# A change to a kernel

A Trainium2 kernel in raw Bass. Each change is traced through the code before it is run; then its result is given, and at the end why.

## The inputs

From the reference program:

~~~python
D_MODEL = 1024
BATCH = 1
SEQ = 1024
DEPTH = 2
DEC_BATCH = 8
DEC_SEQ = 8
PAST_LEN = 8192
PAGE_SIZE = 128
N_BRANCH = 4
D_BRANCH = D_MODEL // N_BRANCH
N_GROUPS = 4
GROUP_DIM = D_BRANCH // N_GROUPS
CONV_A_W = 3
CONV_B_W = 31
POOL_WINDOWS = (2, 4, 8, 16)
POOL_MAX = 16
CHUNK = 128
D_PLE = 256
D_FF = 2816
N_EXPERTS = 8
TOP_K = 2
D_FF_EXPERT = 3584
N_DENSE = (DEPTH + 1) // 2
N_MOE = DEPTH // 2
EPS = 1e-6
OFF_A_H = 0
OFF_A_B = OFF_A_H + D_BRANCH
OFF_A_C = OFF_A_B + D_BRANCH
OFF_CF_A = OFF_A_C + D_BRANCH
OFF_CF_B = OFF_CF_A + D_BRANCH
OFF_POOL = OFF_CF_B + D_BRANCH
OFF_U = OFF_POOL + D_BRANCH
OFF_V = OFF_U + D_BRANCH
OFF_GATE = OFF_V + D_BRANCH
IN_COLS = OFF_GATE + N_BRANCH * D_MODEL
kernel_name = 'gated_conv_pool_sgu_hybrid_step'
~~~

The reference program's inputs, by name, type and shape:

~~~text
x_prompt: float32 [1, 1024, 1024]
x_sample: float32 [8, 8, 1024]
state_conv_a: float32 [2, 8, 2, 256]
state_conv_b: float32 [2, 8, 30, 256]
state_pool: float32 [2, 8, 15, 256]
p_prompt: float32 [2, 1, 1024, 256]
p_sample: float32 [2, 8, 8, 256]
norm_mix_g: float32 [2, 1024]
w_in: float32 [2, 1024, 6144]
conv_a_w: float32 [2, 3, 256]
conv_b_w: float32 [2, 31, 256]
conv_b_bias: float32 [2, 256]
conv_b_ln_g: float32 [2, 256]
conv_b_ln_b: float32 [2, 256]
pool_w: float32 [2, 4, 64, 64]
pool_scale: float32 [2, 256]
sgu_ln_g: float32 [2, 256]
sgu_ln_b: float32 [2, 256]
sgu_w: float32 [2, 4, 128, 128]
sgu_b: float32 [2, 4, 128]
w_branch: float32 [2, 4, 256, 1024]
w_out: float32 [2, 1024, 1024]
norm_ffn_g: float32 [2, 1024]
ffn_w_gate: float32 [1, 1024, 2816]
ffn_w_up: float32 [1, 1024, 2816]
ffn_w_down: float32 [1, 2816, 1024]
router_w: float32 [1, 1024, 8]
moe_w_gate: float32 [1, 8, 1024, 3584]
moe_w_up: float32 [1, 8, 1024, 3584]
moe_w_down: float32 [1, 8, 3584, 1024]
norm_ple_g: float32 [2, 1024]
ple_w_gate: float32 [2, 1024, 1024]
ple_w_proj: float32 [2, 256, 1024]
final_norm_g: float32 [1024]
~~~

## The kernel

This version passes the check below. Parts that the changes do not touch are left out, as marked.

~~~python
from contextlib import ExitStack
import concourse.bass as bass
from concourse import mybir
F32 = mybir.dt.float32
F32R = mybir.dt.float32r
I32 = mybir.dt.int32
U32 = mybir.dt.uint32
ALU = mybir.AluOpType
ACT = mybir.ActivationFunctionType
AXX = mybir.AxisListType.X
P = 128
D = 1024
KC = D // P
DEPTH = 2
SEQ = 1024
NSEQ, DSEQ = 8, 8
NTOK = SEQ + NSEQ * DSEQ
NT = -(-NTOK // P)
DB = 256
# ... lines 20 to 23 left out
BLOCKS = ((0, 384), (384, 384), (768, 320))
# ... lines 25 to 30 left out
EXTRA = -(-NTOK // CAP) - 1
PAIRS = 2 * NTOK
SLOTS = NE + PAIRS // CAP
FFN_GROUPS = DFF // 256
MOE_GROUPS = DFE // 256
XBLK = ((0, 128), (128, 128), (256, CAP - 256))
SIZES = tuple(range(232, CAP + 1, 8))
LIST = SLOTS + 2
# ... lines 39 to 45 stand in the diff
        self.sem, self.n, self.terms = sem, 0, []
    def next(self):
        self.n += 1
        return self.sem
# ... lines 50 to 52 left out
    def at(self, n, mul=1, div=1):
        v = n // div * mul
        for reg, per in self.terms:
            assert per % div == 0
            v = v + reg * (per // div * mul)
        return v
    def before(self, back, mul=1):
        if self.n - back <= 0:
            assert not self.terms, "a wait in a loop against a value that may be zero"
# ... lines 62 to 69 left out
    def do(self, ins, sig=None):
        sig = sig or self.own
        ins.then_inc(sig.next(), 1)
        self.last = (sig, sig.n)
        return self.last
    def sync(self, mark=None):
        sig, n = mark or self.last
        self.eng.wait_ge(sig.sem, sig.at(n))
# ... lines 78 to 81 left out
def leave(counts, starts, per, times):
    for c, n0 in zip(counts, starts):
        assert c.n - n0 == per[c], (c.sem, c.n - n0, per[c])
        c.terms.pop()
        c.n = n0 + times * per[c]
def leave_items(counts, starts, per, reg):
    for c, n0 in zip(counts, starts):
        assert c.n - n0 == per[c], (c.sem, c.n - n0, per[c])
# ... lines 90 to 92 left out
def build(nc, A, O):
# ... lines 94 to 97 left out
    def at(name, shape, dt, off):
        return nc.alloc_sbuf_tensor_at(name, list(shape), dt, offset=off)
    def sb(name, shape, dt=F32):
# ... lines 101 to 103 left out
        off = place[0]
# ... lines 105 to 107 left out
    XHI = sb("XHI", [P, KC, NTOK], F32R)
    XLO = sb("XLO", [P, KC, NTOK], F32R)
# ... lines 110 to 114 left out
    RSTD = sb("RSTD", [P, NTOK])
    T = [sb(f"T{i}", [P, 384]) for i in range(4)]
    IDF = sb("IDF", [P, P])
    IDR = sb("IDR", [P, P], F32R)
    TRIL = sb("TRIL", [P, P])
    ONES = sb("ONES", [P, P])
    PAR = sb("PAR", [P, 4 * 38 + 7 * KC])
    RTOK = sb("RTOK", [P, NT])
# ... lines 123 to 126 left out
    PH = place[0]
    END = nc.sbuf_usable_end
    XHF, XLF = XHI[:].bitcast(F32), XLO[:].bitcast(F32)
# ... lines 130 to 161 left out
    SQS = at("SQS", [P, NTOK], F32, PH + 69632)
# ... lines 163 to 165 left out
    halves_at = lambda name, low, high: tuple(at(name + x, [P, 2, NTOK], F32R, off) for x, off in (("HI", high), ("LO", low)))
# ... lines 167 to 170 left out
    assert AR2 + 4 * NTOK * 4 <= PH + 72896
    OUTST = at("OUTST", [120, DB], F32, PH + 78080)
    PBD = at("PBD", [P, 2, P], F32, PH + 78080 + 1024)
    assert PH + 78080 + 2048 <= END, (PH, END)
    ACC = at("ACC", [P, KC, NTOK], F32, PH)
    HHI = [at(f"HHI{i}", [P, 2, NTOK], F32R, PH + 34816 + 17408 * i) for i in range(2)]
    HLO = [at(f"HLO{i}", [P, 2, NTOK], F32R, PH + 34816 + 17408 * i + 8704) for i in range(2)]
    GS = at("GS", [P, 2, NTOK], F32, PH + 69632)
# ... lines 179 to 185 stand in the diff
        size = 4
        for s in shape[1:]:
            size *= s
        t = at(name, shape, dt, o[0])
# ... lines 190 to 211 left out
    TW = mo("TW", [P, 2, NT])
# ... lines 213 to 222 left out
    SLI = at("SLI", [1, SLOTS], F32, lo + up(24 * NJ) + up(16 * SLOTS))
    XF = at("XF", [P, KC, NTOK], F32, PH + 16384)
    LGT = at("LGT", [NE, NTOK], F32, PH + 51200)
    RWH = at("RWH", [P, KC, NE], F32R, PH + 12288 + 1024)
# ... lines 227 to 233 stand in the diff
    PS = es.enter_context(nc.psum_tensor("PS", [P, 8, 512], F32))
    S = {n: sem(n) for n in (
        "raw_ready0", "raw_ready1", "folded", "hi_ready", "lo_ready", "pw_ready0", "pw_ready1", "pw_hi", "pw_lo",
# ... lines 237 to 245 stand in the diff
    item_kinds = [("col", None)] * 2 + [("col", None), ("col", None), ("row", None)] * (MOE_GROUPS - 1) + [("row", None)]
    T_MOE = 24 + 4 + len(ffn_l) + 4 + 24 + 4
    gain = lambda norm: PAR[:, 152 + norm * KC:152 + (norm + 1) * KC]
    par = lambda l, c, r: PAR[:, (l * 2 + c) * 38 + r:(l * 2 + c) * 38 + r + 1]
# ... lines 250 to 255 left out
        t0, n = BLOCKS[j]
# ... lines 257 to 266 left out
    def tokens(j):
        return min(P, NTOK - j * P)
# ... lines 269 to 276 left out
    Q_FFN = 3 * KC + 6 + 12 + 48 + 18 + 48 + 6 + 48 + 48 + 24
    Q_LAST_DOWN = Q_FFN + 12 + 36 * (FFN_GROUPS - 1)
# ... lines 279 to 281 left out
    MERGE_EARLY = (AR2 - (PH + 34816)) // (NTOK * 4)
    W_MOE = W_MIX1 + 3 * KC + KC + 3 * KC
    def ffn_schedule(n, loops):
        steps = list(groups(n))
# ... lines 286 to 296 stand in the diff
        tile = Count()
        def load(src):
            if tile.n >= RAW:
                sp.wait_ge(S["lo_ready"], lo_value(tile))
            s = tile.n % RAW
            k = src.shape[1]
            sp.dma_start(WRAW[s][:].rearrange("p (k n) -> p k n", k=k), src).then_inc(S[f"raw_ready{s}"], 16)
# ... lines 304 to 309 left out
        def cols(w, c0, n=DB):
            return w.rearrange("(k p) n -> p k n", p=P)[:, :, bass.ds(c0, n)]
        def load_x(block):
            t0, m = BLOCKS[block]
            for j in range(t0 // P, -(-(t0 + m) // P)):
                n = tokens(j)
                src = A["x_prompt"][0, j * P:(j + 1) * P, :] if j < NT - 1 else A["x_sample"].rearrange("s t d -> (s t) d")
                sp.dma_start(XIN[0:n, j, :], src).then_inc(S[f"x_loaded{block}"], 16)
        load_x(0)
        load_x(1)
        for l in range(DEPTH):
            w_in = A["w_in"][l]
            def gate_project(br):
                for j in range(4):
                    load(cols(w_in, OFF_GATE + br * D + j * DB))
# ... lines 325 to 358 left out
            else:
                sp.wait_ge(S["items_ready"], 1)
                extras = sp.value_load(ITEMS[0:1, L_NUM:L_NUM + 1], min_val=0, max_val=SLOTS - NE)
                n_items = extras + NE
# ... lines 363 to 366 left out
                with sp.Fori(0, SLOTS) as it:
                    with sp.If(it < n_items):
# ... lines 369 to 379 left out
                        with sp.Fori(0, MOE_LOOP) as i:
# ... lines 381 to 383 left out
                        leave([tile], st2, {tile: 6}, MOE_LOOP)
                        for s in tail:
                            step(*s)
# ... lines 387 to 399 stand in the diff
        tile = Count()
        kp = [0]
        g.memset(IDF[:], 0.0).then_inc(S["pool_own"], 1)
        g.memset(TRIL[:], 1.0).then_inc(S["pool_own"], 1)
        g.wait_ge(S["pool_own"], 2)
        g.affine_select(out=IDF[:], in_=IDF[:], compare_op=ALU.not_equal, fill=1.0, base=0, pattern=[[-1, P]],
# ... lines 406 to 410 left out
        for l in range(DEPTH):
            for r, n, src in ((R_CB, 31, A["conv_b_w"][l]), (R_CA, 3, A["conv_a_w"][l]), (R_BIAS, 1, A["conv_b_bias"][l:l + 1]),
                              (R_LG, 1, A["conv_b_ln_g"][l:l + 1]), (R_LB, 1, A["conv_b_ln_b"][l:l + 1]), (R_PS, 1, A["pool_scale"][l:l + 1])):
                g.dma_start(PRS[r:r + n, l, :], src).then_inc(S["par_loaded"], 16)
# ... lines 415 to 432 left out
        def fold():
            kind, norm = kinds[kp[0]]
            kp[0] += 1
            if norm is not None:
                s = tile.n % RAW
                g.wait_ge(S["par_ready"], 1)
                g.wait_ge(S[f"raw_ready{s}"], tile.at(tile.n, 16, 2) + 16)
                w = WRAW[s][:].rearrange("p (k n) -> p k n", k=KC)
                g.tensor_tensor(w, w, gain(norm).unsqueeze(2).to_broadcast([P, KC, DB]), ALU.mult).then_inc(S["folded"], 1)
# ... lines 442 to 456 left out
        for d in range(KC):
            for j, (t0, n) in enumerate(BLOCKS):
                w = W_LAST_DOWN + 3 * d + j
                g.wait_ge(S["split_hi"], w + 1)
# ... lines 461 to 473 left out
        g.wait_ge(S["phase_clear"], 1)
        g.dma_start(RW[:], A["router_w"][0].rearrange("(k p) e -> p k e", p=P)).then_inc(S["rw_loaded"], 16)
# ... lines 476 to 479 left out
        for j in range(NT):
# ... lines 481 to 483 left out
            g.wait_ge(S["rows_ready"], j + 1)
# ... lines 485 to 487 left out
        assert NT % 3 == 0
# ... lines 489 to 491 left out
        g.wait_ge(S["items_ready"], 1)
        extras = g.value_load(ITEMS[0:1, L_NUM:L_NUM + 1], min_val=0, max_val=SLOTS - NE)
        n_items = extras + NE
# ... lines 495 to 500 stand in the diff
                g.wait_ge(S["xg_used"], it + 1)
                spacer(g)
                for j, (r0, n) in enumerate(XBLK):
                    g.dma_start(XG[0:n, j, :], XS[bass.ds(row + r0, n), :]).then_inc(S["xg_ready"], 16)
        tile.terms.append((n_items, len(item_kinds)))
        fold(), fold()
        g.wait_ge(S["ys_out"], n_items * 48 + 48)
        spacer(g)
        for j in range(NT):
            n = tokens(j)
            if j >= GATHERS:
                g.wait_ge(S["gather_used"], j - GATHERS + 1)
            for k in range(2):
                g.indirect_dma_start(YG[j % GATHERS][k][0:n, :], None, YS[0:PAIRS, :],
                                     bass.IndirectOffsetOnAxis(ap=POSI[0:n, k, j:j + 1], axis=0)).then_inc(S[f"gathered{j % GATHERS}"], 16)
# ... lines 516 to 518 left out
    def _(pe):
        unit, q, m, pw = Count(), Count(S["mm_done"]), Count(S["misc_done"]), Count()
        split = Count()
        def use(n=1):
            pe.wait_ge(S["lo_ready"], unit.at(unit.n + n))
        def open_bank():
            wait(pe, S["evicted"], q.before(BANKS - 1))
            return q.n % BANKS
        def misc_bank():
            wait(pe, S["misc_free"], m.before(1))
            if m.terms:
                spacer(pe)
            return 6 + m.n % 2
        def product(bank, n, slot, hi, lo, splits=None):
            for k in range(KC):
                if splits is not None:
                    pe.wait_ge(S["split_done"], splits(k))
# ... lines 536 to 540 left out
        def blocks_of(HI, LO, splits=None, between=()):
            slot = unit.n % HL
            for j, (t0, n) in enumerate(BLOCKS):
                b = open_bank()
                product(b, n, slot, lambda k: HI[:, k, t0:t0 + n], lambda k: LO[:, k, t0:t0 + n],
                        (lambda k: splits(j, k)) if splits else None).then_inc(q.next(), 1)
                if j < len(between):
                    between[j]()
        def column_unit(HI, LO, splits=None, between=()):
# ... lines 550 to 559 left out
        def stats():
            pe.wait_ge(S["sq_ready"], sq.take())
            token_sums(SQS)
        def spread():
            pe.wait_ge(S["diag_ready"], diag.take())
            for j, (t0, n) in enumerate(BLOCKS):
                b = misc_bank()
                pe.matmul(PS[:, b, 0:n], ONES[:], T[j][:, 0:n], start=True, stop=True).then_inc(m.next(), 1)
        sq, diag = Count(), Count()
        def gate_project(ready, count, Y, splits=None, between=()):
            def branch(t0, n):
                b = open_bank()
                wh, wl = PWH[pw.n % 2], PWL[pw.n % 2]
                for k in range(2):
                    pe.matmul(PS[:, b, 0:n], wh[:, k, :], Y[0][:, k, t0:t0 + n], start=(k == 0), stop=False)
                    pe.matmul(PS[:, b, 0:n], wh[:, k, :], Y[1][:, k, t0:t0 + n], start=False, stop=False)
                    ins = pe.matmul(PS[:, b, 0:n], wl[:, k, :], Y[0][:, k, t0:t0 + n], start=False, stop=(k == 1))
                ins.then_inc(q.next(), 1)
            for d in range(KC):
                use()
                slot = unit.n % HL
                if d == 0:
                    blocks_of(XHI, XLO, splits, between)
                    pe.wait_ge(S[ready], count)
                    pe.wait_ge(S["pw_lo"], pw.n + 1)
                    for t0, n in BLOCKS:
                        branch(t0, n)
                else:
                    for t0, n in BLOCKS:
                        b = open_bank()
                        product(b, n, slot, lambda k: XHI[:, k, t0:t0 + n], lambda k: XLO[:, k, t0:t0 + n]).then_inc(q.next(), 1)
                        if t0 == 0:
                            pe.wait_ge(S["pw_lo"], pw.n + 1)
                        branch(t0, n)
                unit.n += 1
                pw.n += 1
# ... lines 596 to 609 left out
        def states_out(buf, tmp, pad):
            rows = NSEQ * pad
            lots = -(-rows // 120)
            pe.wait_ge(S["tok_ready"], so.take())
# ... lines 614 to 623 left out
        def down(hi, lo, blocks, after=lambda d: None):
# ... lines 625 to 637 left out
        pe.wait_ge(S["nrs_loaded"], 16 * 7)
        b = misc_bank()
        pe.transpose(PS[:, b, 0:7 * KC], NRS[:], IDF[0:7 * KC, 0:7 * KC]).then_inc(m.next(), 1)
        for block, (t0, n) in enumerate(BLOCKS):
            tiles = range(t0 // P, -(-(t0 + n) // P))
            pe.wait_ge(S[f"x_loaded{block}"], 16 * len(tiles))
            for c in range(KC):
                b = open_bank()
                for j in tiles:
                    w = tokens(j)
                    ins = pe.transpose(PS[:, b, j * P - t0:j * P - t0 + w], XIN[0:w, j, c * P:(c + 1) * P], IDF[0:w, 0:w])
                ins.then_inc(q.next(), 1)
            if block == 1:
                pe.wait_ge(S["par_loaded"], 16 * 12)
                b = misc_bank()
                for l in range(DEPTH):
                    for c in range(2):
# ... lines 655 to 660 stand in the diff
            else:
                use()
                slot = unit.n % HL
                for j, (t0, n) in enumerate(BLOCKS):
                    pe.wait_ge(S["evicted"], KC * (j + 1))
                    b = open_bank()
                    product(b, n, slot, lambda k: XHI[:, k, t0:t0 + n], lambda k: XLO[:, k, t0:t0 + n]).then_inc(q.next(), 1)
# ... lines 668 to 741 left out
            if l == 0:
                hs = Count()
# ... lines 744 to 766 left out
            else:
# ... lines 768 to 803 left out
                hs = Count()
# ... lines 805 to 856 left out
                with pe.Fori(0, SLOTS - NE) as it:
                    with pe.If(it < extras):
# ... lines 859 to 863 left out
                        pe.wait_ge(S["split_done"], hs.take(KC))
# ... lines 865 to 874 left out
                with nc.body("item_begin", valid_engines=[pe.engine]):
# ... lines 876 to 896 left out
                    splits = hs.n
# ... lines 898 to 934 left out
                        aligned_gap(f"gap_{rows}")
                nc.switch_bb("items_end")
                leave(cs, st, per, NE)
# ... lines 938 to 971 stand in the diff
            n = tokens(j)
            for h in range(2):
                b = misc_bank() if h else open_bank()
                spacer(pe)
                for k in range(4):
                    ins = pe.transpose(PS[0:n, b, k * P:(k + 1) * P], XNEW[:, 4 * h + k, j * P:j * P + n], IDF[:])
                ins.then_inc((m if h else q).next(), 1)
    @block.scalar
    def _(act):
        halves, q, m = Count(S["hi_ready"]), Count(), Count()
        fold, req, split = Count(), Count(S["act_done"]), Count(S["split_hi"])
        kp = [0, kinds]
        def convert(misc=False):
            kind, norm = kp[1][kp[0] // 2]
# ... lines 986 to 993 left out
            if misc:
                act.wait_ge(S["misc_done"], m.at(m.n))
            elif q.n:
                act.wait_ge(S["mm_done"], q.at(q.n))
            act.activation(WHI[halves.n % HL][:], raw_view(tile % RAW, half, kind), ACT.Copy).then_inc(halves.next(), 1)
# ... lines 999 to 1001 left out
        def split_x(src, dst, n, added=None):
# ... lines 1003 to 1006 left out
            act.activation(T[2 + split.n % 2][:, 0:n], src, ACT.Square).then_inc(split.next(), 1)
        def norm_sqrt(count=D):
            serve(lambda: act.activation(RTOK[:], RTOK[:], ACT.Sqrt, bias=EPSC[:], scale=1.0 / count))
        def load_pw(w, u):
            if q.n:
                act.wait_ge(S["mm_done"], q.at(q.n))
                if q.terms:
                    act.sem_inc(S["spacer"], 1)
# ... lines 1015 to 1017 left out
        def split_pw():
            act.wait_ge(S[f"pw_ready{pw.n % 2}"], 16 * (pw.n // 2 + 1))
            act.activation(PWH[pw.n % 2][:], PWR[pw.n % 2][:], ACT.Copy).then_inc(S["pw_hi"], 1)
            pw.n += 1
        pw_loads, pw = Count(), Count()
        def split_branch(Y, parts):
            for c in range(2):
                serve(lambda: act.activation(parts[0][:, c, :], Y[:, c, :], ACT.Copy))
# ... lines 1026 to 1028 left out
        def sigmoid_steps(w, following, after=lambda d: None):
# ... lines 1030 to 1047 left out
        def states_out_act(sample, prompt, pad, lots):
            for h in range(lots + 1):
                act.wait_ge(S["stage_full"], so.take())
# ... lines 1051 to 1054 left out
        for j in range(7):
            src = (A["norm_mix_g"][j % 2] if j < 2 else A["norm_ffn_g"][j % 2] if j < 4 else A["norm_ple_g"][j % 2] if j < 6
                   else A["final_norm_g"])
            act.dma_start(NRS[j * KC:(j + 1) * KC, :], src.rearrange("(k p) -> k p", p=P)).then_inc(S["nrs_loaded"], 16)
        for t0, n in BLOCKS:
# ... lines 1060 to 1067 left out
        for block, (t0, n) in enumerate(BLOCKS):
            tiles = range(t0 // P, -(-(t0 + n) // P))
# ... lines 1070 to 1075 left out
        for l in range(DEPTH):
# ... lines 1077 to 1174 left out
            else:
                for j in range(NT):
# ... lines 1177 to 1181 left out
                    for h in range(2):
                        act.wait_ge(S["mm_done"], q.n + 1)
                        src = PS[0:n, q.n % BANKS, :]
                        act.activation(YT[j % 3][0:n, h * 512:h * 512 + 512], src, ACT.Copy, scale=RTOK[0:n, j:j + 1]).then_inc(S["evicted"], 1)
                        q.n += 1
                    act.wait_ge(S["evicted"], q.n)
                    act.sem_inc(S["rows_ready"], 1)
# ... lines 1189 to 1192 left out
                n_items = extras + NE
                cs = [halves, q, m, req, split]
                per = {halves: 2 * len(item_kinds), q: 12 * MOE_GROUPS, m: 14, req: 2 * MOE_GROUPS, split: KC + 2 * MOE_GROUPS}
                main, kp_main = kinds, kp[0]
# ... lines 1197 to 1199 left out
                def prepare(k):
                    act.wait_ge(S["misc_done"], m.at(m.n + 1))
                    act.sem_inc(S["spacer"], 1)
                    act.activation(XSH[:, k, :], PS[:, 6 + m.n % 2, 0:CAP], ACT.Copy, scale=gain(3)[:, k:k + 1]).then_inc(split.next(), 1)
                    m.n += 1
                def item_out(number, row):
                    act.wait_ge(S["ys_out"], number * 48)
                    for j, (r0, n) in enumerate(XBLK):
                        act.wait_ge(S["ys_full"], number * 3 + (j + 1))
                        act.dma_start(YS[bass.ds(row + r0, n), :], YT[j][0:n, :]).then_inc(S["ys_out"], 16)
                def step(kind, g, conv, between=lambda: None):
                    if kind == "GU":
# ... lines 1212 to 1215 left out
                        for f in range(2):
# ... lines 1217 to 1219 left out
                            act.activation(EHI[g % 2][:, f, :], T[split.n % 2][:, 0:CAP], ACT.Copy).then_inc(split.next(), 1)
# ... lines 1221 to 1243 left out
                with act.Fori(0, NE) as e:
# ... lines 1245 to 1248 left out
                    def conv():
                        ahead = kp[0] - 2 * len(item_kinds)
                        if ahead >= 0:
                            with act.If(e > NE - 2):
                                act.wait_ge(S["folded"], fold.at(fold.n + 1 + ahead // 2))
                                act.sem_inc(S["spacer"], 1)
# ... lines 1255 to 1261 left out
                    step(*late, conv, between=lambda: half(0))
                    step(*last, conv, between=lambda: half(1))
                leave(cs, st, per, NE)
                row = act.value_load(ITEMS[0:1, bass.ds(n_items + L_ROW, 1)], min_val=0, max_val=PAIRS)
                item_out(n_items, row)
# ... lines 1267 to 1295 stand in the diff
            for d in range(KC):
                if d < KC - 1:
                    load_pw(A["ple_w_proj"][l], d + 1)
# ... lines 1299 to 1302 left out
                def squares(t0, n):
                    act.wait_ge(S["split_req"], split.at(split.n + 1))
                    x = XNEW[:, d, t0:t0 + n]
                    act.activation(T[2 + split.n % 2][:, 0:n], x, ACT.Square).then_inc(split.next(), 1)
                    if l == 1:
                        act.wait_ge(S["split_hi"], split.at(split.n))
                        act.sem_inc(S["spacer"], 1)
                        act.activation(x, x, ACT.Copy, scale=gain(6)[:, d:d + 1]).then_inc(S["xnew_ready"], 1)
# ... lines 1311 to 1320 left out
            if l == 0:
                for t0, n in BLOCKS:
                    for d in range(KC):
                        act.wait_ge(S["split_req"], split.at(split.n + 1))
                        act.activation(XHI[:, d, t0:t0 + n], XNEW[:, d, t0:t0 + n], ACT.Copy).then_inc(split.next(), 1)
# ... lines 1326 to 1328 left out
        for j in range(NT):
            n = tokens(j)
            if j >= OUTS:
                act.wait_ge(S[f"outputs{j % OUTS}"], 16 * (j // OUTS))
            act.wait_ge(S["misc_done"], m.at(m.n + 1))
            act.sem_inc(S["spacer"], 1)
            act.activation(YOUT[j % OUTS][0:n, 512:D], PS[0:n, 6 + m.n % 2, :], ACT.Copy, scale=RTOK[0:n, j:j + 1]).then_inc(S["misc_free"], 1)
            m.n += 1
            act.wait_ge(S["misc_free"], m.at(m.n))
            act.wait_ge(S["y_full"], j + 1)
            dst = O["y_p"][0, j * P:(j + 1) * P, :] if j < NT - 1 else O["y_s"].rearrange("s t d -> (s t) d")
            act.sem_inc(S["spacer"], 1)
            act.dma_start(dst, YOUT[j % OUTS][0:n, :]).then_inc(S[f"outputs{j % OUTS}"], 16)
        for i in range(OUTS):
            act.wait_ge(S[f"outputs{i}"], 16 * len(range(i, NT, OUTS)))
        act.wait_ge(S["stage_out"], 16 * 7 * DEPTH)
        act.wait_ge(S["v_out"], 32 * DEPTH)
    @block.vector
    def _(dve):
        v = Engine(dve, S["dve_own"])
        conv, q, m = Count(S["lo_ready"]), Count(S["evicted"]), Count(S["misc_free"])
        req, split = Count(S["act_req"]), Count(S["split_done"])
        sreq = Count(S["split_req"])
        kp = [0, kinds]
        def convert():
            kind, norm = kp[1][kp[0] // 2]
# ... lines 1355 to 1358 left out
        def main_ready():
            dve.wait_ge(S["mm_done"], q.at(q.n + 1))
            return PS[:, q.n % BANKS, :]
        def misc_ready():
            dve.wait_ge(S["misc_done"], m.at(m.n + 1))
            return PS[:, 6 + m.n % 2, :]
        pending = []
        def finish_x():
            if not pending:
                return
            d, j, src, n_req, low, add = pending.pop()
            t0, n = BLOCKS[j]
            dve.wait_ge(S["split_hi"], sreq.at(n_req))
# ... lines 1372 to 1376 left out
            sq = T[2 + (n_req - 1) % 2][:, 0:n]
            if d == 0:
                v.do(dve.tensor_copy(SQS[:, t0:t0 + n], sq), split)
            else:
                v.do(dve.tensor_tensor(SQS[:, t0:t0 + n], SQS[:, t0:t0 + n], sq, ALU.add), split)
            v.sync()
        def split_x(d, j, src, low=True, add=True):
            dve.sem_inc(sreq.next(), 1)
            finish_x()
            pending.append((d, j, src, sreq.n, low, add))
        def norm_tokens():
            ps = misc_ready()
            v.do(dve.tensor_copy(RTOK[:, 0:NT - 1], ps[:, 0:NT - 1]))
            v.do(dve.tensor_copy(RTOK[0:64, NT - 1:NT], ps[0:64, NT - 1:NT]), m)
            request()
            v.do(dve.reciprocal(RTOK[:], RTOK[:]))
            v.sync()
        def diagonals():
            for j, (t0, n) in enumerate(BLOCKS):
                whole = n // P
                dst = T[j][:, 0:whole * P].rearrange("p (j t) -> p j t", t=P)
                c0 = t0 // P
                v.do(dve.tensor_tensor(dst, IDF[:].unsqueeze(1).to_broadcast([P, whole, P]),
                                       RTOK[:, c0:c0 + whole].unsqueeze(2).to_broadcast([P, whole, P]), ALU.mult))
# ... lines 1401 to 1404 left out
        def spread_rstd():
            for t0, n in BLOCKS:
                ps = misc_ready()
                v.do(dve.tensor_copy(RSTD[:, t0:t0 + n], ps[:, 0:n]), m)
            v.sync()
        def norm_rows():
            dve.wait_ge(S["row_squares"], NT)
            request()
            v.do(dve.reciprocal(RTOK[:], RTOK[:]))
            v.sync()
        def norm():
            norm_tokens()
            diagonals()
            spread_rstd()
        def request():
            v.sync()
            dve.sem_inc(req.next(), 1)
            dve.wait_ge(S["act_done"], req.at(req.n))
        pw = Count()
        def split_pw():
            dve.wait_ge(S["pw_hi"], pw.n + 1)
            s = pw.n % 2
            v.do(dve.tensor_tensor(PWL[s][:], PWR[s][:], PWH[s][:].bitcast(F32), ALU.subtract))
# ... lines 1428 to 1430 left out
        def split_branch(Y, parts):
            v.sync()
            dve.sem_inc(req.next(), 1)
            dve.sem_inc(req.next(), 1)
            for c in range(2):
                dve.wait_ge(S["act_done"], req.at(req.n - 1 + c))
                v.do(dve.tensor_tensor(parts[1][:, c, :], Y[:, c, :], parts[0][:, c, :].bitcast(F32), ALU.subtract))
            v.sync()
# ... lines 1439 to 1442 left out
        def merge_low(d):
            dve.wait_ge(S["split_hi"], split.at(split.n + 1))
# ... lines 1445 to 1454 left out
        def gate_project(br_first, br_pulls, merge=False):
            def add_branch(d, j, t, served):
                t0, n = BLOCKS[j]
                ps = main_ready()
                dve.wait_ge(S["act_done"], req.at(served))
                dst = MIXED[:, d, t0:t0 + n]
                if br_first:
                    v.do(dve.tensor_tensor(dst, ps[:, 0:n], t, ALU.mult), q)
                    v.sync()
                else:
                    mk = v.do(dve.tensor_tensor(t, ps[:, 0:n], t, ALU.mult), q)
                    v.sync(mk)
                    v.do(dve.tensor_tensor(dst, dst, t, ALU.add))
                    v.sync()
            split_pw()
            for d in range(KC):
                convert()
                if merge and 1 <= d <= MERGE_EARLY:
                    merge_low(d - 1)
                if d == 0:
                    three = [gates(d, j, br_pulls) for j in range(3)]
                for j in range(3):
                    if j == 2 and d < KC - 1:
                        split_pw()
                    add_branch(d, j, *(gates(d, j, br_pulls) if d else three[j]))
                if merge:
                    dve.sem_inc(sreq.next(), 1)
# ... lines 1482 to 1503 left out
        def states_out(buf, tmp, pad, lots):
# ... lines 1505 to 1507 left out
            for h in range(lots + 1):
                n = NSEQ * pad // lots if h < lots else pad
                ps = misc_ready()
                if stage.n:
                    dve.wait_ge(S["stage_out"], 16 * stage.n)
                v.do(dve.tensor_copy(OUTST[0:n, :], ps[0:n, 0:DB]), stage)
# ... lines 1514 to 1519 stand in the diff
        v.do(dve.memset(PBD[:], 0.0))
        for c in range(2):
            for h in range(2):
# ... lines 1523 to 1533 left out
        sqc = Count(S["sq_ready"])
        v.do(dve.memset(RTOK[:], 1.0))
        v.sync()
        dve.sem_inc(S["rtok_clear"], 1)
        ps = misc_ready()
        v.do(dve.tensor_copy(PAR[:, 152:152 + 7 * KC], ps[:, 0:7 * KC]), m)
        v.sync()
        dve.sem_inc(S["par_ready"], 1)
        for j, (t0, n) in enumerate(BLOCKS):
            for c in range(KC):
                ps = main_ready()
                dve.wait_ge(S["split_hi"], sreq.n + 1)
# ... lines 1546 to 1552 left out
        dve.sem_inc(S["split_done"], sreq.n)
# ... lines 1554 to 1556 left out
        for l in range(DEPTH):
            if l:
                for j, (t0, n) in enumerate(BLOCKS):
                    for d in range(KC):
                        dve.wait_ge(S["split_hi"], sreq.at(sreq.n - 3 * KC + j * KC + d + 1))
# ... lines 1562 to 1648 left out
            def conv_b():
                parts = []
# ... lines 1651 to 1847 left out
            else:
                v.do(dve.memset(XG[:], 0.0))
                v.sync()
                dve.sem_inc(S["phase_clear"], 1)
# ... lines 1852 to 1860 left out
                dve.sem_inc(S["tri_ready"], 1)
# ... lines 1862 to 1973 left out
                n_items = extras + NE
# ... lines 1975 to 1984 left out
                def prepare(k):
                    dve.wait_ge(S["split_hi"], split.at(split.n + 1))
# ... lines 1987 to 1995 left out
                def item_out(number, j):
                    r0, n = XBLK[j]
                    if j == 0:
                        dve.wait_ge(S["ys_out"], number * 48)
# ... lines 2000 to 2004 left out
                def step(kind, g, between=lambda d: None):
                    if kind == "GU":
# ... lines 2007 to 2013 left out
                        for f in range(2):
# ... lines 2015 to 2022 left out
                            dve.wait_ge(S["split_hi"], sreq.at(sreq.n))
# ... lines 2024 to 2053 left out
                with dve.Fori(0, NE) as e:
# ... lines 2055 to 2058 left out
                    step(*second, between=lambda u: item_out(place, u) if u < len(XBLK) else None)
                    for s in middle:
                        step(*s)
                    step(*late, between=lambda d: prepare(d // 2) if d % 2 else None)
                    step(*last, between=lambda d: None if d % 2 else prepare(KC // 2 + d // 2))
                leave(cs, st, per, NE)
                kp[0], kp[1] = kp_main + LOOK, kinds
# ... lines 2066 to 2109 stand in the diff
                if not (l == 1 and d >= KC - LOOK):
                    convert()
                def add_gated(j, t, served):
                    t0, n = BLOCKS[j]
                    ps = main_ready()
# ... lines 2115 to 2123 left out
                if d == 0:
                    three = [gates(d, j) for j in range(3)]
                    whole = []
# ... lines 2127 to 2140 left out
            dve.sem_inc(sqc.next(), 1)
# ... lines 2142 to 2146 left out
        for j in range(NT):
            n = tokens(j)
            if j >= OUTS:
                dve.wait_ge(S[f"outputs{j % OUTS}"], 16 * (j // OUTS))
# ... lines 2151 to 2153 left out
            dve.sem_inc(S["y_full"], 1)
# ... lines 2155 to 2178 left out
~~~

## The check

Each version is built for the chip and then run in the instruction-level simulator with its race detector on. The run must end, and the outputs must be finite and agree with the reference within bounds. A version can fail by a data race, a semaphore race, a deadlock, NaN or inf, wrong values, a read of memory that it has not written, or a refusal by the build. The simulator fills memory that was never written with NaN and refuses most reads of bytes that still belong to an earlier tile. The race detector takes semaphore waits and drains, with what follows from them, as order. Queue order serves between TensorE's matmuls and transposes, except in the row-tile case below; on another engine it does not order a compute instruction's write after an earlier compute instruction's read, whatever the distance. It also counts as data races, when nothing orders them, two engines on one PSUM bank and 32-partition quadrant, reads included; two matmuls from different row tiles of one tiling mode into one bank and quadrant; and two Pool instructions in which different Q7 cores both read or both write the same 16 partitions, the cores being counted from each operand's start partition. A wait on an engine's compute instruction covers its earlier compute instructions. Most reads of SBUF or PSUM bytes last written under another tensor's name are refused, padding included.

## Change 1, to the kernel above

~~~diff
--- before.py
+++ after.py
@@ -39,7 +39,7 @@
 L_EXPERT, L_ROW, L_SIZE, L_NUM = (LIST * i for i in range(4))
 RAW, HL, BANKS, LOOK = 2, 4, 6, 3
 OUTS = 6
-GATHERS = 5
+GATHERS = 3
 LEAF = 99
 class Count:
     def __init__(self, sem=None):
@@ -179,7 +179,10 @@
     XNEW = at("XNEW", [P, KC, NTOK], F32, PH)
     PTOK = at("PTOK", [P, NT, DB], F32, PH + 52224)
     PT = at("PT", [P, 2, NTOK], F32, PH + 34816)
-    P_SPLIT = halves_at("PT", PH + 34816, PH + 43520)
+    P_SPLIT = [halves_at("PT", PH + 34816, PH + 43520), halves_at("PTM", PH + 37888, PH + 46592)]
+    PTS = [PT, at("PTM", [P, 2, NTOK], F32, PH + 37888)]
+    PTILE = [at(f"PTILE{j}", [P, DB], F32, off) for j, off in enumerate(
+        [names["RSTD"] + 1024 * i for i in range(4)] + [names["T2"] + 1024 * i for i in range(3)] + [PH + 78080, PH + 79104])]
     YOUT = [at(f"YOUT{i}", [P, D], F32, PH + 34816 + 4096 * i) for i in range(OUTS)]
     o = [PH]
     def mo(name, shape, dt=F32):
@@ -227,7 +230,9 @@
     RWL = at("RWL", [P, KC, NE], F32R, PH + 12288 + 2048)
     TRIS = at("TRIS", [P, P], F32, PH + 12288)
     YG = [[at(f"YG{i}{k}", [P, D], F32, PH + 8192 * i + 4096 * k) for k in range(2)] for i in range(GATHERS)]
-    TC = [at(f"TC{i}", [P, 4, P], F32, PH + 8192 * GATHERS + 2048 * i) for i in range(2)]
+    DG = at("DG", [P, 2, NT, P], F32, PH + 24576)
+    TC = [at(f"TC{i}", [P, 4, P], F32, PH + 33792 + 2048 * i) for i in range(2)]
+    assert 8192 * GATHERS <= 24576 and NT <= 9
     assert SLOTS * NJ * 4 <= 4096 and lo + up(24 * NJ) + up(16 * SLOTS) + 4 * SLOTS <= PH + 80000 <= END - 4 * NE
     XS = nc.dram_tensor("sorted_rows", [PAIRS + CAP, D], F32).ap()
     YS = nc.dram_tensor("expert_rows", [PAIRS + CAP, D], F32).ap()
@@ -237,9 +242,9 @@
         "mm_done", "evicted", "misc_done", "misc_free", "act_req", "act_done", "split_req", "split_hi", "split_done",
         "dve_own", "act_own", "pool_own", "consts", "x_loaded0", "x_loaded1", "x_loaded2", "weighted", "logits_ready", "x_whole", "places_ready", "rtok_ready", "squares_added", "par_loaded", "prs_loaded", "sgu_zeroed", "st_loaded", "sgu_loaded", "pbd_loaded", "pads_clear",
         "diag_ready", "sq_ready", "sgu_weights", "v_ready", "br_a", "br_b", "br_c", "br_d", "yb_ready", "lnsq_ready", "pooled",
-        "stage_full", "stage_out", *(f"outputs{i}" for i in range(OUTS)), "tok_ready", "p_loaded", "p_ready", "mixed_ready", "rows_ready", "rows_gone0", "rows_gone1", "rows_gone2", "tri_ready",
+        "stage_full", "stage_out", *(f"outputs{i}" for i in range(OUTS)), "tok_ready", "p_loaded0", "p_loaded1", "p_ready", "mixed_ready", "rows_ready", "rows_gone0", "rows_gone1", "rows_gone2", "tri_ready",
         "counts_ready", "items_ready", "scattered", "xg_ready", "xg_used", "xs_ready", "ys_full", "ys_out", *(f"gathered{i}" for i in range(GATHERS)), "gather_used", "combined",
-        "xnew_ready", "y_full", "v_out", "par_ready", "rw_loaded", "phase_clear", "nrs_loaded", "rtok_clear", "row_squares", "spacer")}
+        "xnew_ready", "y_full", "v_out", "par_ready", "rw_loaded", "phase_clear", "nrs_loaded", "rtok_clear", "row_squares", "squared", "summed", "weights_ready", "spacer")}
     mix_l = lambda l: [("col", l)] * 4 + [("col", l)] * 4 + [("col", l)] * 3 + [("col", l)] * 4 + [("col", l)] * 1 + [("col", l)] * 8
     ffn_l = [("col", 2)] * 2 + [("col", 2), ("col", 2), ("row", None)] * (FFN_GROUPS - 1) + [("row", None)]
     kinds = mix_l(0) + [("col", None)] * 4 + ffn_l + [("col", 4)] * 4 + mix_l(1) + [("col", None)] * 4 + [("col", 5)] * 4
@@ -286,11 +291,11 @@
         return steps[:1], steps[1:5], steps[1 + 4 * loops:]
     def spacer(eng):
         eng.sem_inc(S["spacer"], 1)
-    def load_p(q, l):
+    def load_p(q, tiles, l):
         for j in range(NT):
             n = tokens(j)
             src = A["p_prompt"][l, 0, j * P:(j + 1) * P, :] if j < NT - 1 else A["p_sample"][l].rearrange("s t d -> (s t) d")
-            q.dma_start(PTOK[0:n, j, :], src).then_inc(S["p_loaded"], 16)
+            q.dma_start(tiles[j][0:n, :], src).then_inc(S[f"p_loaded{l}"], 16)
     block = es.enter_context(nc.Block())
     @block.sync
     def _(sp):
@@ -387,13 +392,9 @@
                         leave_items([tile], st, {tile: len(item_kinds)}, n_items)
             for j in range(4):
                 load(cols(A["ple_w_gate"][l], j * DB))
-                if j == 1:
-                    if l == 0:
-                        sp.wait_ge(S["evicted"], Q_LAST_DOWN)
-                    else:
-                        sp.wait_ge(S["ys_out"], n_items * 48 + 48)
-                        spacer(sp)
-                    load_p(sp, l)
+                if j == 1 and l == 0:
+                    sp.wait_ge(S["evicted"], Q_LAST_DOWN)
+                    load_p(sp, [PTOK[:, i, :] for i in range(NT)], l)
     @block.gpsimd
     def _(g):
         pool = Engine(g, S["pool_own"])
@@ -495,6 +496,7 @@
         row = g.value_load(ITEMS[0:1, L_ROW + 1:L_ROW + 2], min_val=0, max_val=PAIRS)
         for j, (r0, n) in enumerate(XBLK):
             g.dma_start(XG[0:n, j, :], XS[bass.ds(row + r0, n), :]).then_inc(S["xg_ready"], 16)
+        load_p(g, PTILE, 1)
         with g.Fori(0, SLOTS) as it:
             with g.If(it < n_items):
                 row = g.value_load(ITEMS[0:1, bass.ds(it + L_ROW + 2, 1)], min_val=0, max_val=PAIRS)
@@ -655,6 +657,15 @@
                         ins = pe.transpose(PS[:, b, (l * 2 + c) * 38:(l * 2 + c) * 38 + 38], PRS[:, l, c * P:(c + 1) * P], IDF[0:38, 0:38])
                 ins.then_inc(m.next(), 1)
         for l in range(DEPTH):
+            def p_columns(tiles):
+                pe.wait_ge(S[f"p_loaded{l}"], 16 * NT)
+                for c in range(2):
+                    for t0, n in BLOCKS:
+                        b = misc_bank()
+                        for j in range(t0 // P, -(-(t0 + n) // P)):
+                            w = tokens(j)
+                            ins = pe.transpose(PS[:, b, j * P - t0:j * P - t0 + w], tiles[j][0:w, c * P:(c + 1) * P], IDF[0:w, 0:w])
+                        ins.then_inc(m.next(), 1)
             if l:
                 column_unit(XHI, XLO, splits=lambda j, k: W_MIX1 + KC * j + k + 1, between=(stats, spread))
                 column_unit(XHI, XLO)
@@ -938,34 +949,41 @@
                 q_item = q.at(q.n)
                 for j in range(len(XBLK)):
                     item_out(j)
+                p_columns([t[:] for t in PTILE])
+                sums = misc_bank()
+                def sum_squares(j):
+                    n = tokens(j)
+                    for h in range(2):
+                        pe.wait_ge(S["squared"], 2 * j + h + 1)
+                        for k in range(4):
+                            ins = pe.matmul(PS[0:n, sums, j:j + 1], TC[h][:, k, 0:n], ONES[:, 0:1], start=(h == 0 and k == 0), stop=(h == 1 and k == 3))
+                        if j < NT - 1 or h == 0:
+                            ins.then_inc(S["summed"], 1)
+                    return ins
+                pe.wait_ge(S["weights_ready"], 1)
                 for j in range(NT):
                     n = tokens(j)
-                    pe.wait_ge(S["combined"], j + 1)
+                    pe.wait_ge(S[f"gathered{j % GATHERS}"], 32 * (j // GATHERS + 1))
                     for h in range(2):
-                        b = misc_bank()
+                        b = open_bank()
                         dst = PS[:, b, 0:4 * P].rearrange("p (k t) -> p k t", k=4)[:, :, 0:n]
                         pe.matmul(dst, IDR[:], XHI[:, 4 * h:4 * h + 4, j * P:j * P + n], start=True, stop=False)
                         pe.matmul(dst, IDR[:], XLO[:, 4 * h:4 * h + 4, j * P:j * P + n], start=False, stop=False)
                         for k in range(4):
                             c0 = (4 * h + k) * P
-                            ins = pe.matmul(PS[:, b, k * P:k * P + n], YG[j % GATHERS][0][0:n, c0:c0 + P], IDF[0:n, 0:n], start=False, stop=(k == 3))
-                        ins.then_inc(m.next(), 1)
-            def p_columns():
-                pe.wait_ge(S["p_loaded"], 16 * NT * (l + 1))
-                for c in range(2):
-                    for t0, n in BLOCKS:
-                        b = misc_bank()
-                        for j in range(t0 // P, -(-(t0 + n) // P)):
-                            w = tokens(j)
-                            ins = pe.transpose(PS[:, b, j * P - t0:j * P - t0 + w], PTOK[0:w, j, c * P:(c + 1) * P], IDF[0:w, 0:w])
-                        ins.then_inc(m.next(), 1)
+                            for e in range(2):
+                                ins = pe.matmul(PS[:, b, k * P:k * P + n], YG[j % GATHERS][e][0:n, c0:c0 + P], DG[0:n, e, j, 0:n], start=False,
+                                                stop=(k == 3 and e == 1))
+                        ins.then_inc(q.next(), 1)
+                    if j:
+                        sum_squares(j - 1)
+                sum_squares(NT - 1).then_inc(m.next(), 1)
             if l == 0:
                 last_down = W_FFN + 6 * FFN_GROUPS
-                gate_project("p_ready", 1, P_SPLIT, splits=lambda j, k: last_down + 3 * k + j + 1,
-                             between=(lambda: (p_columns(), stats()), spread))
+                gate_project("p_ready", 1, P_SPLIT[0], splits=lambda j, k: last_down + 3 * k + j + 1,
+                             between=(lambda: (p_columns([PTOK[:, i, :] for i in range(NT)]), stats()), spread))
             else:
-                p_columns()
-                gate_project("p_ready", 2, P_SPLIT, splits=lambda j, k: hs.at(hs.n + min(6 * j + 6, 2 * NT)), between=(stats, spread))
+                gate_project("p_ready", 2, P_SPLIT[1], splits=lambda j, k: hs.at(hs.n + min(6 * j + 6, 2 * NT)), between=(spread,))
         stats()
         pe.wait_ge(S["xnew_ready"], 3 * KC)
         for j in range(NT):
@@ -1267,29 +1285,24 @@
                 m.n += 6
                 kp[0], kp[1] = kp_main + LOOK, kinds
                 fold.n += (LOOK + 1) // 2
-                def weigh(j):
-                    n = tokens(j)
-                    act.wait_ge(S[f"gathered{j % GATHERS}"], 32 * (j // GATHERS + 1))
-                    y0 = YG[j % GATHERS][0][0:n, :]
-                    act.activation(y0, y0, ACT.Copy, scale=TW[0:n, 0, j:j + 1]).then_inc(S["weighted"], 1)
                 load_pw(A["ple_w_proj"][1], 0)
-                weigh(0)
+                split_branch(PTS[1], P_SPLIT[1])
+                m.n += 6
                 for j in range(NT):
                     n = tokens(j)
-                    if j + 1 < NT:
-                        weigh(j + 1)
                     for h in range(2):
-                        act.wait_ge(S["misc_done"], m.at(m.n + 1))
+                        act.wait_ge(S["mm_done"], q.at(q.n + 1))
                         act.sem_inc(S["spacer"], 1)
-                        src = PS[:, 6 + m.n % 2, 0:4 * P].rearrange("p (k t) -> p k t", k=4)[:, :, 0:n]
-                        act.activation(XHI[:, 4 * h:4 * h + 4, j * P:j * P + n], src, ACT.Copy)
-                        if j or h:
-                            act.wait_ge(S["split_done"], split.at(split.n - 1))
-                            act.sem_inc(S["spacer"], 1)
-                        act.activation(TC[h][:, :, 0:n], src, ACT.Square).then_inc(split.next(), 1)
-                        m.n += 1
-            split_branch(PT, P_SPLIT)
-            m.n += 6 + 1
+                        src = PS[:, q.n % BANKS, 0:4 * P].rearrange("p (k t) -> p k t", k=4)[:, :, 0:n]
+                        act.activation(XHI[:, 4 * h:4 * h + 4, j * P:j * P + n], src, ACT.Copy).then_inc(split.next(), 1)
+                        if j:
+                            act.wait_ge(S["summed"], 2 * (j - 1) + h + 1)
+                        act.activation(TC[h][:, :, 0:n], src, ACT.Square).then_inc(S["squared"], 1)
+                        q.n += 1
+                m.n += 1
+            if l == 0:
+                split_branch(PTS[0], P_SPLIT[0])
+                m.n += 6 + 1
             norm_sqrt()
             m.n += 3
             split_pw()
@@ -1514,6 +1527,14 @@
                 v.sync()
                 dve.sem_inc(m.next(), 1)
         tok, stage = Count(S["tok_ready"]), Count(S["stage_full"])
+        def p_columns(whole, parts):
+            for c in range(2):
+                for t0, n in BLOCKS:
+                    ps = misc_ready()
+                    v.do(dve.tensor_copy(whole[:, c, t0:t0 + n], ps[:, 0:n]), m)
+            v.sync()
+            split_branch(whole, parts)
+            dve.sem_inc(S["p_ready"], 1)
         for t_, val in ((ONES, 1.0), (EPSC, EPS)):
             v.do(dve.memset(t_[:], val))
         v.do(dve.memset(BDRAW[:], 0.0))
@@ -2066,44 +2087,25 @@
                 for j in range(len(XBLK)):
                     item_out(n_items, j)
                 dve.wait_ge(S["act_done"], req.at(req.n))
-                def combine(j):
-                    n = tokens(j)
-                    y0, y1 = YG[j % GATHERS][0][0:n, :], YG[j % GATHERS][1][0:n, :]
-                    dve.wait_ge(S["weighted"], j + 1)
-                    v.do(dve.scalar_tensor_tensor(y0, y1, TW[0:n, 1, j:j + 1], y0, ALU.mult, ALU.add))
-                    v.sync()
-                    dve.sem_inc(S["combined"], 1)
-                combine(0)
+                for e in range(2):
+                    v.do(dve.tensor_tensor(DG[:, e], IDF[:].unsqueeze(1).to_broadcast([P, NT, P]), TW[:, e, :].unsqueeze(2).to_broadcast([P, NT, P]), ALU.mult))
+                v.sync()
+                dve.sem_inc(S["weights_ready"], 1)
+                p_columns(PTS[1], P_SPLIT[1])
                 for j in range(NT):
                     n = tokens(j)
-                    if j + 1 < NT:
-                        combine(j + 1)
                     for h in range(2):
-                        dve.wait_ge(S["split_hi"], split.at(split.n + 1))
-                        spacer(dve)
-                        ps = PS[:, 6 + m.n % 2, 0:4 * P].rearrange("p (k t) -> p k t", k=4)[:, :, 0:n]
+                        dve.wait_ge(S["squared"], 2 * j + h + 1)
+                        ps = PS[:, q.n % BANKS, 0:4 * P].rearrange("p (k t) -> p k t", k=4)[:, :, 0:n]
                         x0 = XLO[:, 4 * h:4 * h + 4, j * P:j * P + n]
-                        v.do(dve.tensor_tensor(x0, ps, XHF[:, 4 * h:4 * h + 4, j * P:j * P + n], ALU.subtract), m)
-                        sq = SQS[:, j * P:j * P + n]
-                        squares = TC[h][:, :, 0:n].rearrange("p k t -> p t k")
-                        if h == 0:
-                            v.do(dve.tensor_reduce(sq, squares, AXX, ALU.add), split)
-                        else:
-                            v.do(dve.tensor_reduce(T[2][:, 0:n], squares, AXX, ALU.add), split)
-                            v.sync()
-                            v.do(dve.tensor_tensor(sq, sq, T[2][:, 0:n], ALU.add))
-                            v.sync()
+                        v.do(dve.tensor_tensor(x0, ps, XHF[:, 4 * h:4 * h + 4, j * P:j * P + n], ALU.subtract), q)
+                        v.sync()
+                        dve.sem_inc(split.next(), 1)
                     dve.sem_inc(S["gather_used"], 1)
                 sreq.n += 2 * NT
                 dve.sem_inc(S["split_req"], 2 * NT)
-                dve.sem_inc(sqc.next(), 1)
-            for c in range(2):
-                for t0, n in BLOCKS:
-                    ps = misc_ready()
-                    v.do(dve.tensor_copy(PT[:, c, t0:t0 + n], ps[:, 0:n]), m)
-            v.sync()
-            split_branch(PT, P_SPLIT)
-            dve.sem_inc(S["p_ready"], 1)
+            if l == 0:
+                p_columns(PTS[0], P_SPLIT[0])
             norm()
             split_pw()
             for d in range(KC):
~~~

### Trace

1. Hunks in order.
 - GATHERS goes from 5 to 3.
 - P_SPLIT and PTS become pairs. PTM is new at PH+37888. PTILE0-8 lie over RSTD, T2/T3 and PH+78080/79104.
 - DG is added at PH+24576, and TC moves to PH+33792.
 - Semaphores p_loaded0/1, squared, summed and weights_ready are added.
 - load_p takes its tile list. SP loads P only for l=0, and Pool loads PTILE for l=1 before its item loop.
 - PE: p_columns moves up, the combine goes to main banks, two weighted matmuls replace one, and squares are summed in bank `sums`.
 - ACT: weigh is gone, split_branch comes early, and the tile loop waits on mm_done.
 - DVE: combine and the reductions are gone. DG and p_columns are added.

2. Space. YG takes 3*8192 = 24576. DG takes 2*9*128*4 = 9216, ending at 33792. TC takes 4096, ending at 37888. PTM and PTMLO take 2*1088*4 = 8704, ending at 46592. PTMHI ends at 55296. These are disjoint. `halves_at` puts HI at the high offset and LO at the low one, so LO replaces Y in place after HI was made, as for l=0. T2+T3 give 3072 bytes, exactly three PTILEs, and RSTD has 4352 for four. The last PTILE ends at PH+80128, which the assert on PH+78080+2048 bounds.

3. P load. Nine Pool DMAs each add 16 to p_loaded1, and PE waits for 144. l=0 has its own semaphore, so no increments mix. Does Pool write RSTD or T2 under a reader? Pool first waits `items_ready`, set late by DVE, after the norm and router work it shares with those tiles. Whether the expert steps use T2/T3 is in left-out lines; the printed ACT line uses `T[split.n % 2]`, that is T0 and T1. Whether the last layer-1 OUTST store has landed before PTILE7 is written also rests on left-out lines.

4. Overwriting PTILE. RSTD is next written in spread_rstd, and T0-T2 in diagonals. DVE gets there only after six misc_ready waits, whose misc_done increments come from the transposes that read PTILE. This is ordered.

5. SP no longer waits for ys_out before the P load. PTILE is away from PTOK, so that wait is not needed for it. DG and PTM are now written by DVE without ys_out, though. Does YT, still being stored by the last item_out, lie in PH+24576..33792 or PH+37888..55296? YT's address is left out. The rows phase writes YT near the use of XF (PH+16384..51200), which suggests YT is above XF, but the strip up to 55296 stays unproved. Expert operands in that range were read by PE matmuls that DVE's item_out follows.

6. DG. `IDF[:]` broadcast times `TW[:, e, :]` is fp32 SBUF with all operands starting at partition 0, which is legal for VectorE. It reads TW[64:128, :, 8], where the removed weigh and combine read only 0:n. Was that tail written? The writer is left out. Routing on [P, ..., NT] tiles normally fills all partitions, and RTOK is preset to 1.0 for its tail. It stays a risk. weights_ready follows v.sync, so PE reads finished DG.

7. PE tile j=0: gathered0 >= 32, both DMAs in full. j=3: gathered0 >= 64. j=8: gathered2 >= 96. Pool at j=3 waits gather_used >= 1, and at j=8 >= 6. DVE increments it after both subtracts, each of which waited on squared, which waited on mm_done of the matmuls reading YG. The slot is free.

8. Values. lhsT is YG[0:n, c0:c0+P] and rhs is the diagonal DG[0:n, e, j, 0:n], so the output is [feature, token] = weight * Y. Both experts are summed. The first matmul has start over all four k columns, the rest accumulate. This matches weigh plus combine.

9. Banks. open_bank waits for evicted at q.n-5, so bank q%6 is free. PE, ACT and DVE each add 18 to q. ACT reads the bank twice and signals squared on the second read. DVE waits `squared >= 2j+h+1`, then subtracts and increments evicted. Two engines never read that bank together. The squared wait also covers ACT's earlier XHI copy, so XHF is complete. XHI and XLO are overwritten only after their matmuls finished.

10. Spacer question: the new open_bank is followed directly by a matmul on a register wait. The same form stands in `branch`, where open_bank precedes an F32R matmul. The new first matmul is also F32R (IDR), so the operand dtype does not differ.

11. Sums. Bank `sums` is reserved with m not advanced until the end. For column j, start at h=0,k=0 clears has_written bits over bank and quadrants but not data (the Trainium skill, PSUM page), so earlier finished columns survive. No second column is open meanwhile. The last tile writes rows 0-63, and norm_tokens reads `ps[0:64, NT-1:NT]`, so unwritten rows are not read.

12. TC reuse. For j=1,h=0 ACT waits summed >= 1, for j=1,h=1 >= 2, for j=8,h=1 >= 16. summed reaches 17, since only the last matmul goes to misc_done. PE issues products for j before sum_squares(j-1), whose squares depend only on products j-1. No cycle.

13. misc counts. PE does 6 p_columns, 1 sums, 3 spread. DVE does 6, 1, 3. ACT adds 6, then 1, then 3. For l=0 it is 6+1 and then 3. Spread's first bank waits for all six copies freed. All agree.

14. Skipped stats. DVE drops sqc.next for l=1 and PE drops the matching stats call, so the final stats count still agrees. SQS is not needed in this norm. split_done gets 18 increments, each after v.sync. The wait for block 0 is hs+6, for block 1 hs+12, for block 2 hs+18. sreq and split_req still add 18, and ACT's split adds 18.

15. Start order. DVE's p_columns needs PE's, which need p_loaded1 and, through misc_bank, the `misc_free` increments of DVE's earlier copies. ACT serves split_branch after load_pw and DVE raises req twice. PE then waits on weights_ready, set by DVE before p_columns. p_ready reaches 2 for l=1. The chain is acyclic.

16. Weighing. All printed counts, banks and reuse waits close. The riskiest access is DVE's and ACT's writing of DG and PTM with the last YT stores possibly in flight; only the unseen placement closes it. Next come the TW tail and PTILE7 over OUTST. The riskiest access visible in full, TC reuse, is closed by `act.wait_ge(S["summed"], 2 * (j - 1) + h + 1)`. The forecast is a pass; if it fails, a data race is likeliest.

Verdict before the run: it passes the check (chance of passing: 64 in 100).

### Result

The version passed the check. It also gave the right result on a Trainium2 chip.

## Why change 1 passed

A near version failed with a data race:

~~~text
PsumBankConflict: PSUM bank conflict (core 0): DVE READ(PS) and the earlier Activation READ(PS) both use PSUM bank 7, partitions 0-31, and nothing orders them: the earlier instruction is Activation instruction #2229 and engine DVE is only synchronized with Activation instructions through #2228.
Prior Instruction I-44709 : ACT Activation out=[dt.float32@TC0_188_set:[[512, 128], [1, 512]]] in=[dt.float32@PS_set+3584:[[4096, 128], [1, 512]], 0, 1, 0] func=ActivationFunctionType.Square  update:S[squared]++1
[cut]
~~~

From that version to this one (the hunks that bear on the fault; 6 others are left out):

~~~diff
--- before.py
+++ after.py
@@ -1292,13 +1292,13 @@
                     n = tokens(j)
                     for h in range(2):
-                        act.wait_ge(S["misc_done"], m.at(m.n + 1))
+                        act.wait_ge(S["mm_done"], q.at(q.n + 1))
                         act.sem_inc(S["spacer"], 1)
-                        src = PS[:, 6 + m.n % 2, 0:4 * P].rearrange("p (k t) -> p k t", k=4)[:, :, 0:n]
+                        src = PS[:, q.n % BANKS, 0:4 * P].rearrange("p (k t) -> p k t", k=4)[:, :, 0:n]
                         act.activation(XHI[:, 4 * h:4 * h + 4, j * P:j * P + n], src, ACT.Copy).then_inc(split.next(), 1)
                         if j:
                             act.wait_ge(S["summed"], 2 * (j - 1) + h + 1)
                         act.activation(TC[h][:, :, 0:n], src, ACT.Square).then_inc(S["squared"], 1)
-                        m.n += 1
-                q.n += 1
+                        q.n += 1
+                m.n += 1
             if l == 0:
                 split_branch(PTS[0], P_SPLIT[0])
@@ -2096,12 +2096,10 @@
                     n = tokens(j)
                     for h in range(2):
-                        dve.wait_ge(S["split_hi"], split.at(split.n + 1))
-                        spacer(dve)
-                        ps = PS[:, 6 + m.n % 2, 0:4 * P].rearrange("p (k t) -> p k t", k=4)[:, :, 0:n]
+                        dve.wait_ge(S["squared"], 2 * j + h + 1)
+                        ps = PS[:, q.n % BANKS, 0:4 * P].rearrange("p (k t) -> p k t", k=4)[:, :, 0:n]
                         x0 = XLO[:, 4 * h:4 * h + 4, j * P:j * P + n]
-                        v.do(dve.tensor_tensor(x0, ps, XHF[:, 4 * h:4 * h + 4, j * P:j * P + n], ALU.subtract), split)
+                        v.do(dve.tensor_tensor(x0, ps, XHF[:, 4 * h:4 * h + 4, j * P:j * P + n], ALU.subtract), q)
                         v.sync()
-                        dve.wait_ge(S["squared"], 2 * j + h + 1)
-                        dve.sem_inc(m.next(), 1)
+                        dve.sem_inc(split.next(), 1)
                     dve.sem_inc(S["gather_used"], 1)
                 sreq.n += 2 * NT
~~~

The place most easily broken is the PSUM bank that two engines read in turn. ACT reads each product bank twice: `ACT.Copy` into `XHI`, which increments `split`, then `ACT.Square` into `TC[h]`, which increments `squared`. DVE then reads the same bank to subtract. The line that keeps this right is `dve.wait_ge(S["squared"], 2 * j + h + 1)` before the subtract. It covers the Square and, being a wait on an ACT instruction, the Copy before it.

The near version waited before its subtract on `S["split_hi"]` at `split.at(split.n + 1)`, a count met by the Copy. Its `squared` wait came only after the subtract. The message fits: DVE is synchronized through #2228, while #2229 is the Square, reading `PS_set+3584`, which is 7*512, so bank 7. Two reads by different engines on one bank and quadrant conflict. The message states this, and the Trainium skill's PSUM page reports it as a hardware error, reads against reads included.

In the original kernel the Square itself incremented `split`, so the `split_hi` wait covered both reads. The change moved that increment to the Copy, and this version moved the DVE wait to `squared`. The eviction increment on `q` then rides on the subtract, after both ACT reads.

The trace in hindsight. The forecast was right. Step 9 decided it: it quotes the wait `squared >= 2j+h+1` and concludes that the two engines never read that bank together, which is the hazard the near version hit. No conclusion is false here, but step 12's "depend only on products j-1" is too narrow: for j-1 >= 1 the Square also waits on `summed` for tile j-2, whose sums PE issued earlier, so there is still no cycle. Recounted: 18 products, 17 `summed` increments, last TC wait 16, `p_loaded1` at 144, PTILE end PH+80128. Steps 3, 5 and 6 rested on left-out lines (OUTST and T2/T3 use, the place of YT, the tail of TW); step 5's placement of YT and step 10's spacer argument were partly guesses. The check's pass settles these doubts for the simulator, and the separate chip run gave the right result. Step 16 ranked the unseen YT placement and TC reuse above the shared bank reads that the near version shows to be the sharp edge.

To carry over. When a completion increment moves from the last to an earlier of several reads of a PSUM bank by one engine, check that every other engine's later access to that bank is ordered after the last read by waits or drains, directly or through another engine, even if both only read.
